# A change to a kernel

A Trainium2 kernel in Tile. Each change is traced through the code before it is run; then its result is given, and at the end why.

## The inputs

From the reference program:

~~~python
D_MODEL = 1024
BATCH = 1
SEQ = 1024
DEPTH = 1
CHUNK = 64
N_META = 16
Q_BLOCK = 128
N_PAD = Q_BLOCK - N_META
PREFIX = N_PAD + N_META
MIX_WIDTH = D_MODEL
RET_HEADS = 4
RET_DV = (MIX_WIDTH // 2) // RET_HEADS
RET_DK = RET_DV // 2
FOX_HEADS = 8
FOX_DH = (MIX_WIDTH // 2) // FOX_HEADS
D_FF = 2816
CONV_W = 3
ROPE_BASE = 10000.0
EPS = 1e-6
NEG = -1e30
RET_QK = RET_HEADS * RET_DK
RET_V = RET_HEADS * RET_DV
FOX_W = FOX_HEADS * FOX_DH
SPLIT_POINTS = (RET_QK, 2 * RET_QK, 2 * RET_QK + RET_V, 2 * RET_QK + 2 * RET_V,
                2 * RET_QK + 2 * RET_V + FOX_W, 2 * RET_QK + 2 * RET_V + 2 * FOX_W,
                2 * RET_QK + 2 * RET_V + 3 * FOX_W)
IN_WIDTH = 2 * RET_QK + 2 * RET_V + 3 * FOX_W + FOX_HEADS
kernel_name = "hymba_retention_fox_convffn_block"
_drawn_inputs = setup_inputs
def setup_inputs(seed: int = 0) -> dict:
    key = jax.random.key(seed)
    ks = jax.random.split(key, 13)
    f32 = jnp.float32
    return {
        "x": jax.random.normal(ks[0], (BATCH, SEQ, D_MODEL), f32),
        "meta_tokens": jax.random.normal(ks[1], (N_META, D_MODEL), f32),
        "attn_norm_g": 1.0 + 0.02 * jax.random.normal(ks[2], (DEPTH, D_MODEL), f32),
        "w_in": jax.random.normal(ks[3], (DEPTH, D_MODEL, IN_WIDTH), f32) * D_MODEL ** -0.5,
        "fox_forget_b": jax.random.uniform(ks[4], (DEPTH, FOX_HEADS), f32, 1.0, 5.0),
        "ret_norm_g": 1.0 + 0.02 * jax.random.normal(ks[5], (DEPTH, RET_V), f32),
        "w_out": jax.random.normal(ks[6], (DEPTH, MIX_WIDTH, D_MODEL), f32) * MIX_WIDTH ** -0.5,
        "ffn_norm_g": 1.0 + 0.02 * jax.random.normal(ks[7], (DEPTH, D_MODEL), f32),
        "w_up": jax.random.normal(ks[8], (DEPTH, D_MODEL, 2 * D_FF), f32) * D_MODEL ** -0.5,
        "conv_w": jax.random.normal(ks[9], (DEPTH, CONV_W, D_FF), f32) * CONV_W ** -0.5,
        "conv_b": 0.02 * jax.random.normal(ks[10], (DEPTH, D_FF), f32),
        "w_down": jax.random.normal(ks[11], (DEPTH, D_FF, D_MODEL), f32) * D_FF ** -0.5,
        "final_norm_g": 1.0 + 0.02 * jax.random.normal(ks[12], (D_MODEL,), f32),
    }
def setup_inputs(seed=0):
    import zlib
    import numpy as np
    out = dict(_drawn_inputs(seed))
    spreads = {}
    factors = {'attn_norm_g': 2.919,
     'ret_norm_g': 6.514,
     'ffn_norm_g': 4.136,
     'conv_b': 6.086,
     'final_norm_g': 2.891}
    for name, (base, spread) in spreads.items():
        noise = np.random.default_rng([zlib.crc32(name.encode()), seed]).standard_normal(out[name].shape)
        drawn = base * np.exp(spread * noise) if base else spread * noise
        out[name] = __import__('jax').numpy.asarray(drawn.astype(out[name].dtype))
    for name, factor in factors.items():
        out[name] = (out[name] * factor).astype(out[name].dtype)
    return out
~~~

## The kernel

This version passes the check below. Parts that the changes do not touch are left out, as marked.

~~~python
from contextlib import ExitStack, nullcontext
import numpy as np
import concourse.bass as bass
import concourse.tile as tile
from concourse import mybir
from concourse.bass import bass_isa
from concourse._compat import with_exitstack
F32 = mybir.dt.float32
F32R = mybir.dt.float32r
AF = mybir.ActivationFunctionType
ALU = mybir.AluOpType
PSUM = bass.MemoryType.PSUM
DRAM = bass.MemoryType.DRAM
P = 128
NM = 16
NF = 1024
NT = NM + NF
Q0 = 14
NQ = NT - Q0
KT = 8
NH_R = 4
NH_F = 8
NFT = 22
EPS = 1e-6
NEG = -1e30
CH_T = [(0, 346), (346, 348), (694, 346)]
CH_Q = [(0, 342), (342, 342), (684, 342)]
TT = [(0, NM)] + [(NM + P * j, P) for j in range(8)]
KTILES = [(P * j, min(P, NT - P * j)) for j in range(9)]
S_AG, S_FG, S_LG, S_RG = 0, 8, 16, 24
S_CW, S_CB, S_FB, S_END = 28, 94, 116, 124
FX = {}
# ... lines 33 to 41 left out
CHUNKS = [(14, 242), (256, 256), (512, 256), (768, 272)]
CW = 272
XG = [0, NM + 256, NM+512, NM+768, NT]
# ... lines 45 to 51 left out
RV = 3
# ... lines 53 to 57 left out
RB = 2
# ... lines 59 to 71 left out
SUME = [255, 0, 0]
OUTE = [127, 8, 66]
@with_exitstack
def tile_hymba_block(ctx, tc, xt, wrv0, wrv1, wft, wout, wup, wdn, small, cst, rope, dtab, out):
    nc = tc.nc
    act, dve, pool, pe, sp = nc.scalar, nc.vector, nc.gpsimd, nc.tensor, nc.sync
    def f(t):
        return t.bitcast(F32)
    def mk(es, name, bufs=1, **kw):
        return es.enter_context(tc.tile_pool(name=name, bufs=bufs, reuse_waits="tile", **kw))
    cp = mk(ctx, "const")
    dr = ctx.enter_context(tc.tile_pool(name="dram", bufs=1, space=DRAM))
    eps_ = ExitStack()
    pj = mk(eps_, "psj", 3, space=PSUM)
    pq = mk(eps_, "psq", 3, space=PSUM)
    pv = mk(eps_, "psv", 2, space=PSUM)
    names = {id(pj): "psj", id(pq): "psq", id(pv): "psv"}
    mix_d = [dr.tile([P, NQ], F32, name=f"mix{k}") for k in range(KT)]
    def bank(pl):
        n = names[id(pl)]
        return pl.tile([P, 512], F32, tag=n, name=n)
    sm = cp.tile([P, S_END], F32, name="sm")
    idf = cp.tile([P, P], F32, name="idf")
# ... lines 95 to 106 stand in the diff
    def rstd(d, n, src, scale, pl):
        pc, fc = (104, 10) if n == NT else (114, 9)
        ps = bank(pl)
        for c in range(fc):
            pe.matmul(ps[:pc, c:c + 1], lhsT=src[:, c::fc], rhs=ones, start=True, stop=True)
        r = cp.tile([P, 10], F32, tag="rst", name="rst", bufs=2)
        act.activation(r[:pc, :fc], ps[:pc, :fc], AF.Sqrt, bias=epsc[:pc], scale=scale)
        dve.reciprocal(r[:pc, :fc], r[:pc, :fc])
        sp.dma_start(d.rearrange("o (p c) -> (o p) c", c=fc), r[:pc, :fc])
    sp_ = mk(ctx, "st", 2)
    wa = ExitStack()
    xp = mk(wa, "xp")
    xh = xp.tile([P, KT, NT], F32R, name="xh")
    xl = xp.tile([P, KT, NT], F32R, name="xl")
    rb = xp.tile([P, NT], F32, name="rb")
    wf = mk(wa, "wf", 2)
    wge = ExitStack()
    wg = mk(wge, "wg", 2)
    def stage(nm, dt=F32):
        return sp_.tile([P, NT], dt, tag="st", name=nm)
    def load_ft(name, eng_lo, after=None):
        off = FX[name]
        hs, ls = [], []
        for half in range(2):
            raw = wf.tile([P, 520], F32, tag="raw", name="f_raw", bufs=RB)[:, :512]
            with tc.issue_after(after.ins) if after is not None else nullcontext():
                sp.dma_start(raw, wft[:, off + half * 512:off + (half + 1) * 512])
            h = wg.tile([P, 4, P], F32R, tag="fh", name="f_hi")
            l = wg.tile([P, 4, P], F32R, tag="fl", name="f_lo")
            split(h, l, raw.rearrange("p (a b) -> p a b", b=P), eng_lo)
            hs.append(h)
            ls.append(l)
        return hs, ls
    def proj_t(unit, chunks, t0):
        hs, ls = unit
        pss = [bank(pj) for _ in chunks]
        for k in range(KT):
            w_h, w_l = hs[k // 4][:, k % 4, :], ls[k // 4][:, k % 4, :]
# ... lines 145 to 149 left out
    def proj_n(wt, k, ps, t0, c0, w):
        w_h, w_l = wt[k]
# ... lines 152 to 155 left out
    def load_rv(p, wr, pool_, k):
        w = RVW[p]
        raw = pool_.tile([P, 520], F32, tag="raw", name="rv_raw", bufs=RV)
        sp.dma_start(raw[:, :w], (wrv0, wrv1)[p][:, k * w:(k + 1) * w])
        h = wr.tile([P, 520], F32R, tag="rh", name="rv_hi", bufs=8)
        l = wr.tile([P, 520], F32R, tag="rl", name="rv_lo", bufs=8)
        split(h[:, :w], l[:, :w], raw[:, :w], (dve if RVE == "dve" or (RVE == "mix" and k % 2) else pool) if p == 0 else (dve, pool)[W1[k]])
        return h, l
    def forget_gates(bb, z):
        n = 9 * NH_F
        zf = z.rearrange("p a b -> p (a b)")
        t1, t2, t3, t4 = [bb.tile([P, n], F32, tag=f"fg{i}", name=f"fg{i}") for i in range(4)]
        dve.scalar_tensor_tensor(t1, zf, -1.0, zf, op0=ALU.mult, op1=ALU.max)
        act.activation(t1, t1, AF.Exp, scale=-1.0)
        dve.tensor_scalar(t2, t1, 1.0, None, op0=ALU.add)
        dve.tensor_scalar(t3, t2, -1.0, None, op0=ALU.add)
        dve.tensor_scalar(t4, t3, 0.0, None, op0=ALU.is_equal)
        act.activation(t2, t2, AF.Ln)
        dve.tensor_tensor(t2, t2, t4, op=ALU.add)
        dve.tensor_tensor(t3, t3, t4, op=ALU.add)
        dve.reciprocal(t3, t3)
        dve.tensor_tensor(t1, t1, t3, op=ALU.mult)
        dve.tensor_tensor(t1, t1, t2, op=ALU.mult)
        dve.tensor_scalar(t2, zf, 0.0, None, op0=ALU.min)
        dve.tensor_tensor(t2, t2, t1, op=ALU.subtract)
        tri = bb.tile([P, 2 * P], F32, tag="tri", name="tri")
        sp.dma_start(tri, cst[:, P:3 * P])
        ps = bank(pq)
        pe.matmul(ps[:, :n], lhsT=tri[:, :P], rhs=t2, start=True, stop=True)
        pe.matmul(ps[:, n:2 * n], lhsT=tri[:, P:], rhs=t2, start=True, stop=True)
        cs = bb.tile([P, n], F32, tag="fg3", name="cs")
        cp_ = bb.tile([P, n], F32, tag="fg1", name="cp")
        dve.tensor_scalar(cs, ps[:, :n], -1.0, None, op0=ALU.mult)
        dve.tensor_copy(cp_, ps[:, n:2 * n])
        for j in range(1, 8):
            c = slice(NH_F * j, NH_F * (j + 1))
# ... lines 192 to 201 stand in the diff
        dts = []
        for s in range(2):
            dt = bk.tile([P, 514], F32, tag="dt", name="dt", bufs=2)
            sp.dma_start(dt, dtab[2 * p + s])
            dts.append(dt)
        rss = [bb.tile([P, P], F32, tag="rs", name="rs", bufs=2) for _ in range(2)]
        r2s = [None, None]
        if p == 0:
            z = bk.tile([P, 9, NH_F], F32, tag="z", name="z")
            pool.memset(z, 200.0)
        ev = [0]
        for b in range(4):
            T0 = NM + 256 * b
            js = ([0] if b == 0 else []) + [2 * b + 1, 2 * b + 2]
            g0, g1 = TT[js[0]][0], T0 + 256
            qs = Q0 if b == 0 else T0
            nq_ = g1 - qs
            nqs, nks, vns = {}, {}, {}
            rj = rts[max(i for i in range(len(rts)) if XT[i] <= js[-1])]
            for j in js:
                t0, r = TT[j]
                tb = bk.tile([P, 384], F32, tag="ropet", name="ropet", bufs=3)
                sp.dma_start(tb[:r], rope[p, :r, j * 384:(j + 1) * 384])
                if ps_first is not None and b == 0:
                    ps = ps_first[0][j]
                else:
                    ps = bank(pj)
                    for k in range(KT):
                        proj_n(wt, k, ps, t0, 0, rw)
                y = bk.tile([P, 4, 2, 32], F32, tag="ry", name="ry", bufs=2)
                act.activation(y[:r].rearrange("p a b c -> p (a b c)"), ps[:r, :256], AF.Copy, scale=rj[:r, j:j + 1])
# ... lines 233 to 254 left out
            for nm in ("ka", "qa", "ql", "kb", "qb"):
                ops[nm] = bk.tile([P, CW], F32R, tag=nm, name=nm, bufs=2)
                def src(j, r):
# ... lines 258 to 261 left out
                for j in js:
                    t0, r = TT[j]
# ... lines 264 to 269 left out
            for j in js:
                t0, r = TT[j]
# ... lines 272 to 284 left out
            for s in range(2):
                h = 2 * p + s
                k2, q2, ql = ops["ka" if s == 0 else "kb"], ops["qa" if s == 0 else "qb"], ops["ql"]
# ... lines 288 to 290 left out
                for (j, q_) in keys:
                    t0, r = TT[j]
# ... lines 293 to 305 left out
                po = bank(pv)
# ... lines 307 to 312 left out
                for i, (j, q_) in enumerate(keys):
                    r = TT[j][1]
                    n = g1 - q_
                    o_ = po[:, q_ - qs:nq_]
# ... lines 317 to 321 left out
                if b < 3:
# ... lines 323 to 328 left out
                    R = rss[s]
                    tmp = bb.tile([P, P], F32, tag="rtmp", name="rtmp", bufs=1)
# ... lines 331 to 344 left out
        def fin():
            for s in range(2):
# ... lines 347 to 349 left out
                if RP[p]:
                    rs_ = bb.tile([P, NQ], F32, tag="rss", name="rss")
                    pool.partition_all_reduce(rs_, sq, P, bass_isa.ReduceOp.add)
                    sp.dma_start(ro_d[h], rs_[0:1, :])
                    r = cp.tile([P, 10], F32, tag="rst", name="rst", bufs=2)
                    ro2 = ro_d[h].rearrange("o (p c) -> (o p) c", c=9)
                    sp.dma_start(r[:114, :9], ro2)
                    act.activation(r[:114, :9], r[:114, :9], AF.Sqrt, bias=epsc[:114], scale=1.0 / P)
                    dve.reciprocal(r[:114, :9], r[:114, :9])
                    sp.dma_start(ro2, r[:114, :9])
                else:
                    rstd(ro_d[h], NQ, sq, 1.0 / P, pv)
                if p == 1:
                    sp.dma_start(mix_d[h], ots[s])
            if p == 0:
                forget_gates(bb, z)
        return fin, ots
    eg = ExitStack()
    gp = mk(eg, "gp", 2, side="right")
    ra = ExitStack()
    wr = mk(ra, "wr")
    bk = mk(ra, "bk")
    sp.dma_start(sm, small)
    pool.memset(ones, 1.0)
    pool.memset(epsc, EPS)
    warm = cp.tile([P, 1], F32, name="warm")
    act.activation(warm, ones, AF.Sqrt)
    xs_ = ExitStack()
    xsp = mk(xs_, "xsp", 3)
    acc = stage("acc")
    XW = max(b - a for a, b in zip(XG, XG[1:]))
    lx = []
    wt0 = []
    zt = xsp.tile([P, 640], F32R, name="zt")
# ... lines 384 to 390 stand in the diff
        c0, c1 = XG[gi], XG[gi + 1]
        n = c1 - c0
        xs = xsp.tile([P, XW], F32, tag="xs", name="xs", bufs=XB)[:, :n]
        lx.append(sp.dma_start(xs, xt[:, k * NT + c0:k * NT + c1]))
        if gi == 0:
            wt0.append(load_rv(0, wr, xsp, k))
        g = sm[:, S_AG + k:S_AG + k + 1]
        act.activation(xh[:, k, c0:c1], xs, AF.Copy, scale=g)
        dve.scalar_tensor_tensor(xl[:, k, c0:c1], xs, g, f(xh)[:, k, c0:c1], op0=ALU.mult, op1=ALU.subtract)
        if k == 0:
            act.activation(acc[:, c0:c1], xs, AF.Square)
        else:
            sq = xsp.tile([P, XW], F32, tag="sqx", name="sq", bufs=2)[:, :n]
            if XS[gi] == 0:
                dve.tensor_tensor(sq, xs, xs, op=ALU.mult)
            elif XS[gi] == 1:
                pool.tensor_tensor(sq, xs, xs, op=ALU.mult)
            else:
                act.activation(sq, xs, AF.Square)
            (dve if XAD[gi] == 0 else pool).tensor_tensor(acc[:, c0:c1], acc[:, c0:c1], sq, op=ALU.add)
    def rt_cols(tiles, dst, c0):
        ps = bank(pv)
        for i, (t0, r) in enumerate(tiles):
            m = min(P, NT - t0)
            pe.matmul(ps[:m, i:i + 1], lhsT=acc[:, t0:t0 + m], rhs=ones, start=True, stop=True)
        n = len(tiles)
        parts = [(P, 0, n)] if tiles[-1][0] + P <= NT else [(P, 0, n - 1), (tiles[-1][1], n - 1, n)]
        for m, i, e in parts:
            r_ = dst[:m, c0 + i:c0 + e]
            act.activation(r_, ps[:m, i:e], AF.Sqrt, bias=epsc[:m], scale=1.0 / 1024)
            dve.reciprocal(r_, r_)
    for k in range(KT):
        load_x(k, 0)
        if k == KT - 1:
            rt_cols(TT[:3], rts[0], 0)
        for j in range(3):
            proj_n(wt0, k, ps_first[0][j], TT[j][0], 0, 264)
        for j in range(3):
            proj_n(wt0, k, ps_first[1][j], TT[j][0], 264, 256)
    for gi in range(1, len(rts)):
        for k in range(KT):
            load_x(k, gi)
        rt_cols(TT[XT[gi]:XT[gi + 1]], rts[gi], XT[gi])
    sp.dma_start(idf, cst[:, 0:P])
    dve.tensor_copy(idr, idf)
    ro_d = [dr.tile([1, NQ], F32, name=f"ro{h}") for h in range(4)]
    def norms():
        for i, r in enumerate(rts):
            dve.tensor_copy(r9[:, XT[i]:XT[i + 1]], r[:, XT[i]:XT[i + 1]])
        rb_d = dr.tile([1, NT], F32, name="rb_d")
        ps = bank(pv)
        pe.transpose(ps[:9, :P], r9, idf)
        act.copy(rT, ps[:9, :P])
# ... lines 444 to 455 stand in the diff
    mixg_d = [dr.tile([P, NQ], F32, name=f"mixg{h}") for h in range(7)]
    def gate(h, gt, o, late=False):
        for ps, (a, n) in zip(proj_t(load_ft(f"rg{h}", (dve, pool)[GL[h]], lx[-1] if h == 0 else None), CH_Q, Q0), CH_Q):
            dve.tensor_tensor(gt[:, a:a + n], ps[:, :n], rb[:, Q0 + a:Q0 + a + n], op=ALU.mult)
        act.activation(gt, gt, AF.Silu)
        if late:
            sp.dma_start(o, ro_d[h].to_broadcast([P, NQ]))
            dve.tensor_tensor(gt, gt, o, op=ALU.mult)
            sp.dma_start(o, mix_d[h])
        dve.scalar_tensor_tensor(gt, gt, sm[:, S_RG + h:S_RG + h + 1], o, op0=ALU.mult, op1=ALU.mult)
        sp.dma_start(mixg_d[h] if late else mix_d[h], gt)
    def scale_rows(k):
        raw, rc = stage("sraw")[:, :NQ], stage("src")[:, :NQ]
        sp.dma_start(raw, mix_d[k])
        sp.dma_start(rc, ro_d[k].to_broadcast([P, NQ]))
        dve.tensor_tensor(raw, raw, rc, op=ALU.mult)
        sp.dma_start(mixg_d[k], raw)
    gate(0, stage("gate")[:, :NQ], ots[0])
# ... lines 474 to 520 stand in the diff
            raws[u] = []
            for hf in range(2):
                raw = wf.tile([P, 520], F32, tag="raw", name="f_raw", bufs=RB)[:, :512]
                sp.dma_start(raw, wft[:, off + hf * 512:off + (hf + 1) * 512])
                raws[u].append(raw)
    def w_split(u):
        if u < len(units_w):
            wts[u] = []
            for raw in raws.pop(u):
                h = wg.tile([P, 4, P], F32R, tag="fh", name="f_hi")
# ... lines 531 to 771 stand in the diff
                ma = mk(so, "ma")
# ... lines 773 to 798 stand in the diff
    pj = mk(ctx, "psj", 3, space=PSUM)
    pq = mk(ctx, "psq", 3, space=PSUM)
    pv = mk(ctx, "psv", 2, space=PSUM)
    names.update({id(pj): "psj", id(pq): "psq", id(pv): "psv"})
    fh = ExitStack()
    hp = mk(fh, "hp", side="right")
    hss = [hp.tile([P, 2, NQ], F32R, name=f"hs{d}") for d in range(KT)]
    wo = mk(so, "wo")
    acc2 = wo.tile([P, NQ], F32, name="acc2")
    for d in range(KT):
        raw = wo.tile([P, 1024], F32, tag="raw", name="wo_raw", bufs=2)
        sp.dma_start(raw, wout[d])
        wh = wo.tile([P, 1024], F32R, tag="uh", name="wo_h", bufs=2)
        wl = wo.tile([P, 1024], F32R, tag="ul", name="wo_l", bufs=2)
        split(wh, wl, raw, pool)
        pss = [bank(pj if d % 2 == 0 else pq) for _ in CH_Q]
        for k in range(KT):
            for i, (w_, hl) in enumerate(((wh, 0), (wh, 1), (wl, 0))):
                for ps, (a, n) in zip(pss, CH_Q):
                    pe.matmul(ps[:, :n], lhsT=w_[:, k * P:(k + 1) * P], rhs=ms[k][hl][:, a:a + n],
                              start=(k == 0 and i == 0), stop=(k == KT - 1 and i == 2))
        for ps, (a, n) in zip(pss, CH_Q):
            dve.tensor_tensor(H[d][:, a:a + n], ps[:, :n], H[d][:, a:a + n], op=ALU.add)
        g = sm[:, S_FG + d:S_FG + d + 1]
        act.activation(hss[d][:, 0, :], H[d], AF.Copy, scale=g)
        dve.scalar_tensor_tensor(hss[d][:, 1, :], H[d], g, f(hss[d])[:, 0, :], op0=ALU.mult, op1=ALU.subtract)
        if d == 0:
            act.activation(acc2, H[d], AF.Square)
        else:
            sq = wo.tile([P, NQ], F32, tag="sq3", name="sq3", bufs=2)
            act.activation(sq, H[d], AF.Square)
            (pool if d < 6 else dve).tensor_tensor(acc2, acc2, sq, op=ALU.add)
# ... lines 831 to 837 left out
    def up(ft):
        hs, ls = [], []
        for half in range(2):
            raw = wu.tile([P, 1024], F32, tag="raw", name="u_raw", bufs=1)
# ... lines 842 to 856 left out
        at = fw.tile([P, NQ], F32, tag="at", name="at")
        for ps, (a, n) in zip(pa, CH_Q):
# ... lines 859 to 864 left out
        act.activation(ca, ca, AF.Silu, bias=sm[:, S_CB + ft:S_CB + ft + 1])
# ... lines 866 to 869 left out
        for ps, (a, n) in zip(pb, chb):
# ... lines 871 to 881 left out
    def down(sts, c0, n, d):
        ps = bank(pq)
        for i, (u, wh, wl) in enumerate(sts):
            w_h, w_l = wh[:, d * P:(d + 1) * P], wl[:, d * P:(d + 1) * P]
# ... lines 886 to 890 left out
    prev = []
# ... lines 892 to 921 left out
    for ci, (c0, n) in enumerate(FCH):
        ac = es.tile([P, 512], F32, tag="ac", name="ac3")[:, :n]
        for d in range(KT):
# ... lines 925 to 928 left out
            else:
                sq = es.tile([P, 512], F32, tag="sq4", name="sq4", bufs=4)[:, :n]
                act.activation(sq, hsl, AF.Square)
                last = (pool if SUME[ci] & (1 << d) else dve).tensor_tensor(ac, ac, sq, op=ALU.add)
        ps = bank(pj)
# ... lines 934 to 939 left out
        pr = bank(pv)[:, :n]
# ... lines 941 to 945 left out
        if ci in (0, len(FCH) - 1):
# ... lines 947 to 964 left out
        for j, (t0, r) in enumerate(TT):
# ... lines 966 to 982 left out
def _pack(inputs):
# ... lines 984 to 991 left out
    base = {"rg": 1024, "fq": 1536, "fk": 2048, "fv": 2560}
# ... lines 993 to 997 left out
    sm = np.concatenate([v(a["attn_norm_g"][0]), v(a["ffn_norm_g"][0]), v(a["final_norm_g"]), v(a["ret_norm_g"][0])]
# ... lines 999 to 1016 left out
~~~

## The check

Each version is built for the chip and then run in the instruction-level simulator with its race detector on. The run must end, and the outputs must be finite and agree with the reference within bounds. A version can fail by a data race, a semaphore race, a deadlock, NaN or inf, wrong values, a read of memory that it has not written, or a refusal by the build. The simulator fills memory that was never written with NaN and refuses most reads of bytes that still belong to an earlier tile. Tile gives a tile its slot at its first write; tiles of one tag take their slots in the order in which the code first writes them, while other ready work may be reordered; a deadlock over slots is found when the kernel is built.

## Change 1, to the kernel above

~~~diff
--- before.py
+++ after.py
@@ -95,12 +95,10 @@
     idr = cp.tile([P, P], F32R, name="idr")
     ones = cp.tile([P, 1], F32, name="ones")
     epsc = cp.tile([P, 1], F32, name="epsc")
-    c_d = dr.tile([9, NH_F * P], F32, name="c_d")
+    c_d = dr.tile([3, 9 * NH_F * P], F32, name="c_d")
     rts = [cp.tile([P, 9], F32, name=f"rts{i}") for i in range(len(XG) - 1)]
-    rtk = cp.tile([P, 9], F32, name="rtk")
     r9 = cp.tile([P, 9], F32, name="r9")
     rT = cp.tile([9, P], F32, name="rT")
-    rT2 = cp.tile([9, P], F32, name="rT2")
     def split(hi, lo, src, eng_lo):
         act.copy(hi, src)
         eng_lo.tensor_tensor(lo, src, f(hi), op=ALU.subtract)
@@ -192,10 +190,15 @@
             dve.tensor_tensor(cp_[:, c], cp_[:, c], cp_[:, NH_F * (j - 1):NH_F * j], op=ALU.add)
         dve.tensor_tensor(cs[:, NH_F:], cs[:, NH_F:], cp_[:, :n - NH_F], op=ALU.subtract)
         pst = bank(pq)
-        pe.transpose(pst[:n, :P], cs, idf)
-        ct = bb.tile([P, 2 * P], F32, tag="tri", name="ct")[:n, :P]
-        act.copy(ct, pst[:n, :P])
-        sp.dma_start(c_d.rearrange("j (h p) -> (j h) p", p=P), ct)
+        ct = bb.tile([P, 2 * P], F32, tag="tri", name="ct")
+        for i in range(3):
+            c_ = bb.tile([P, n], F32R, tag="fg0", name="cpc")
+            dve.tensor_copy(c_, cs)
+            if i < 2:
+                dve.tensor_tensor(cs, cs, f(c_), op=ALU.subtract)
+            pe.transpose(pst[:n, :P], f(c_), idf)
+            act.copy(ct[:n, :P], pst[:n, :P])
+            sp.dma_start(c_d[i:i + 1, :].rearrange("o (r p) -> (o r) p", p=P), ct[:n, :P])
     def retention(p, wt, ps_first):
         rw = RVW[p] - 256
         ots = [gp.tile([P, NQ], F32, tag="g", name="ot") for _ in range(2)]
@@ -384,7 +387,6 @@
     pool.memset(f(zt), 0.0)
     for _ in range(WARM):
         pe.matmul(bank(pv), lhsT=zt[:, 0:P], rhs=zt[:, P:], start=True, stop=True)
-    pool.memset(rT2, 0.0)
     pool.memset(r9, 0.0)
     ps_first = ([bank(pj) for _ in range(3)], [bank(pq) for _ in range(3)])
     def load_x(k, gi):
@@ -444,12 +446,6 @@
         sp.dma_start(rb_d[:, 0:NM], rT[0:1, 0:NM])
         sp.dma_start(rb_d[:, NM:].rearrange("o (j p) -> (o j) p", p=P), rT[1:9, :])
         sp.dma_start(rb, rb_d.to_broadcast([P, NT]))
-        sp.dma_start(rT2[0:8, :], rb_d[:, 0:NF].rearrange("o (j p) -> (o j) p", p=P))
-        sp.dma_start(rT2[8:9, 0:NM], rb_d[:, NF:])
-    def norms_k():
-        ps = bank(pv)
-        pe.transpose(ps[:, :9], rT2, idf[:9, :9])
-        act.copy(rtk, ps[:, :9])
     xs_.close()
     bb = mk(ra, "bb")
     fin, ots = retention(0, wt0, ps_first)
@@ -474,47 +470,51 @@
     fin()
     wt1 = [load_rv(1, wr, bb, k) for k in range(KT)]
     gate(1, stage("gate")[:, :NQ], ots[1])
-    norms_k()
     retention(1, wt1, None)[0]()
     for k in range(2):
         scale_rows(k)
-    for h in (2, 3):
-        gt, o = [gp.tile([P, NQ], F32, tag="g", name=n) for n in ("gate", "aux")]
-        gate(h, gt, o, True)
     ra.close()
     wge.close()
     eg.close()
     eps_.close()
     ef = ExitStack()
-    pS, pT, pO, pj = (mk(ef, n, 2, space=PSUM) for n in ("psS", "psT", "psO", "psD"))
+    pS = mk(ef, "psS", 3, space=PSUM)
+    pO, pj = (mk(ef, n, 2, space=PSUM) for n in ("psO", "psD"))
+    pT = mk(ef, "psT", 1, space=PSUM)
     names.update({id(pS): "psS", id(pT): "psT", id(pO): "psO", id(pj): "psD"})
     fa = ExitStack()
     fp = mk(fa, "fp", 1, side="right")
     wg = mk(wa, "wx", 4)
-    NS = 1152
-    qrs = [fp.tile([P, P], F32R, name=f"qr{i}") for i in range(4)]
-    for t in qrs:
-        pool.memset(f(t), 0.0)
+    HS = (slice(0, 64), slice(64, P))
     m7 = []
-    mtri = fp.tile([P, P], F32R, name="mtri")
-    mrem = fp.tile([P, NM], F32R, name="mrem")
+    msk = fp.tile([P, P], F32R, name="msk")
     mk_ = stage("mk")
-    mb_ = mk_[:, P + NM:P + 2 * NM]
-    pool.memset(mk_[:, 0:P + 2 * NM], 0.0)
-    pool.affine_select(mk_[:, 0:P], mk_[:, 0:P], pattern=[[-1, P]], compare_op=ALU.is_ge, fill=NEG, base=0,
-                       channel_multiplier=1)
-    pool.affine_select(mk_[:, P:P + NM], mk_[:, P:P + NM], pattern=[[-1, NM]], compare_op=ALU.is_ge, fill=NEG, base=0,
-                       channel_multiplier=1)
-    pool.affine_select(mb_, mb_, pattern=[[-1, NM]], compare_op=ALU.is_ge, fill=NEG, base=-NM, channel_multiplier=1)
-    pool.affine_select(mb_, mb_, pattern=[[0, NM]], compare_op=ALU.is_ge, fill=0.0, base=-NM, channel_multiplier=1)
-    dve.tensor_tensor(mrem, mk_[:, P:P + NM], mb_, op=ALU.add)
-    dve.tensor_copy(mtri, mk_[:, 0:P])
-    class Pair:
-        pass
-    pairs = [Pair() for _ in range(4)]
-    units_w = [f"{n}{p}" for p in range(4) for n in ("fq", "fk", "fv")]
-    raws = {}
-    wts = {}
+    pool.memset(mk_[:, :P], 0.0)
+    pool.affine_select(mk_[:, :P], mk_[:, :P], pattern=[[1, P]], compare_op=ALU.is_ge, fill=NEG, base=0,
+                       channel_multiplier=-1)
+    dve.tensor_copy(msk, mk_[:, :P])
+    k1, kB, q1, qB, qm = [[fp.tile([P, NT], F32R, name=f"{n}{s}") for s in range(2)]
+                          for n in ("k1", "kB", "q1", "qB", "qm")]
+    one3 = fp.tile([3, NT], F32, name="one3")
+    pool.memset(one3, 1.0)
+    for s in range(2):
+        o = 64 - 64 * s
+        pool.memset(f(kB[s])[o:o + 32], 1.0)
+        pool.memset(f(kB[s])[o + 32:o + 64], 0.0)
+        for t in (qB[s], qm[s]):
+            pool.memset(f(t)[o:o + 64], 0.0)
+            sp.dma_start(f(t)[o:o + 3], one3)
+    vaH = [fp.tile([P, 9, 3, 64], F32R, name=f"vaH{i}") for i in range(2)]
+    vaL = [fp.tile([P, 9, 3, 64], F32R, name=f"vaL{i}") for i in range(2)]
+    for i in range(2):
+        pool.memset(f(vaH[i])[:, :, 1, :], 1.0)
+        pool.memset(f(vaL[i])[:, :, 1, :], 0.0)
+    mxs = [fp.tile([P, 9, 3], F32, name=f"mx{i}") for i in range(2)]
+    for t in mxs:
+        pool.memset(t, NEG)
+    md = [dr.tile([2, 9 * P], F32, name=f"md{i}") for i in range(2)]
+    units_w = ["fq0", "fk0", "fv0", "fq1", "fk1", "fv1", "rg2", "fq2", "fk2", "fv2", "rg3", "fq3", "fk3", "fv3"]
+    raws, wts, qst, kst = {}, {}, {}, {}
     def w_dma(u):
         if u < len(units_w):
             off = FX[units_w[u]]
@@ -531,241 +531,233 @@
                 l = wg.tile([P, 4, P], F32R, tag="fl", name="f_lo")
                 split(h, l, raw.rearrange("p (a b) -> p a b", b=P), dve)
                 wts[u].append((h, l))
-    def q_half(pr, s):
-        h_, o_ = (slice(0, 64), slice(64, P)) if s == 0 else (slice(64, P), slice(0, 64))
-        qh = fp.tile([P, NT], F32R, tag="q2h", name="q2h", bufs=3)
-        ql = fp.tile([P, NT], F32R, tag="q2l", name="q2l", bufs=3)
-        act.copy(qh[h_], pr.qst[h_])
-        dve.tensor_tensor(ql[h_], pr.qst[h_], f(qh)[h_], op=ALU.subtract)
-        sp.dma_start(f(qh)[o_], f(qh)[h_])
-        sp.dma_start(f(ql)[o_], f(ql)[h_])
-        pr.q[s] = (qh, ql)
-    def k_half(pr, s):
-        h_, o_ = (slice(0, 64), slice(64, P)) if s == 0 else (slice(64, P), slice(0, 64))
-        k2 = fp.tile([P, NT], F32R, tag="k2", name="k2", bufs=3)
-        act.copy(k2[h_], pr.kst[h_])
-        dve.tensor_tensor(k2[o_], pr.kst[h_], f(k2)[h_], op=ALU.subtract)
-        pr.k[s] = k2
-    def dense(hooks):
-        w_dma(0)
-        w_split(0)
-        u = 0
-        for p in range(4):
-            pr = pairs[p]
-            pr.q, pr.k = [None, None], [None, None]
-            for nm in ("q", "k"):
-                w_dma(u + 1)
-                st = stage(f"{nm}st")
-                for ci, (a, n) in enumerate(CH_T):
-                    ps = bank(pj)
-                    for k in range(KT):
-                        w_h, w_l = (t[:, k % 4, :] for t in wts[u][k // 4])
-                        for i, (w_, x_) in enumerate(((w_h, xh), (w_h, xl), (w_l, xh))):
-                            pe.matmul(ps[:, :n], lhsT=w_, rhs=x_[:, k, a:a + n],
-                                      start=(k == 0 and i == 0), stop=(k == KT - 1 and i == 2))
-                            yield 5
-                    if nm == "q":
-                        dve.scalar_tensor_tensor(st[:, a:a + n], ps[:, :n], 0.125, rb[:, a:a + n],
-                                                 op0=ALU.mult, op1=ALU.mult)
-                    else:
-                        dve.tensor_tensor(st[:, a:a + n], ps[:, :n], rb[:, a:a + n], op=ALU.mult)
-                    if ci == 0:
-                        w_split(u + 1)
-                if nm == "q":
-                    pr.qst = st
-                    q_half(pr, 0)
-                    if p == 0 or free[p - 1]:
-                        q_half(pr, 1)
-                    else:
-                        hooks.append(lambda pr=pr: q_half(pr, 1))
+    def v_tiles(vst, p):
+        for g0 in (0, 4, 8):
+            js = range(g0, min(9, g0 + 4))
+            r = KTILES[g0][1]
+            T = bank(pT)
+            for j in js:
+                pe.transpose(T[:r, (j - g0) * P:(j - g0 + 1) * P], vst[:, P * j:P * j + r], idf)
+            src = T[:r, :len(js) * P].rearrange("p (j s e) -> p j s e", s=2, e=64)
+            hi, lo = vaH[p % 2][:r, g0:g0 + len(js), 0::2, :], vaL[p % 2][:r, g0:g0 + len(js), 0::2, :]
+            act.copy(hi, src)
+            dve.tensor_tensor(lo, src, f(hi), op=ALU.subtract)
+    def gate_tail(h, gt):
+        act.activation(gt, gt, AF.Silu)
+        o = stage("aux")[:, :NQ]
+        sp.dma_start(o, ro_d[h].to_broadcast([P, NQ]))
+        dve.tensor_tensor(gt, gt, o, op=ALU.mult)
+        sp.dma_start(o, mix_d[h])
+        dve.scalar_tensor_tensor(gt, gt, sm[:, S_RG + h:S_RG + h + 1], o, op0=ALU.mult, op1=ALU.mult)
+        sp.dma_start(mixg_d[h], gt)
+    def dense():
+        for u, nm in enumerate(units_w):
+            kind, i_ = nm[:2], int(nm[2])
+            w_dma(u + 1)
+            chunks = CH_Q if kind in ("fq", "rg") else CH_T
+            t0 = Q0 if kind in ("fq", "rg") else 0
+            if kind in ("fq", "fk"):
+                st = fp.tile([P, NT], F32, tag=kind, name=kind)
+                (qst if kind == "fq" else kst)[i_] = st
+            else:
+                st = stage("vst" if kind == "fv" else "gate")
+                st = st[:, :NQ] if kind == "rg" else st
+            for ci, (a, n) in enumerate(chunks):
+                ps = bank(pj)
+                for k in range(KT):
+                    w_h, w_l = (t[:, k % 4, :] for t in wts[u][k // 4])
+                    for i, (w_, x_) in enumerate(((w_h, xh), (w_h, xl), (w_l, xh))):
+                        pe.matmul(ps[:, :n], lhsT=w_, rhs=x_[:, k, t0 + a:t0 + a + n],
+                                  start=(k == 0 and i == 0), stop=(k == KT - 1 and i == 2))
+                        yield 160
+                rbs = rb[:, t0 + a:t0 + a + n]
+                if kind == "fq":
+                    dve.scalar_tensor_tensor(st[:, t0 + a:t0 + a + n], ps[:, :n], 0.125, rbs, op0=ALU.mult, op1=ALU.mult)
                 else:
-                    pr.kst = st
-                    k_half(pr, 0)
-                    if p == 0 or free[p - 1]:
-                        k_half(pr, 1)
-                    else:
-                        hooks.append(lambda pr=pr: k_half(pr, 1))
-                u += 1
-            w_dma(u + 1)
-            va = fp.tile([P, 9, 2, P], F32R, tag="va", name="va", bufs=2)
-            pool.memset(f(va)[:, 8, :, :], 0.0)
-            for g0 in (0, 4, 8):
-                ps = bank(pj)
-                js = range(g0, min(9, g0 + 4))
-                for j in js:
-                    t0, r = KTILES[j]
-                    c = (j - g0) * P
-                    for k in range(KT):
-                        w_h, w_l = (t[:, k % 4, :] for t in wts[u][k // 4])
-                        for i, (w_, x_) in enumerate(((w_h, xh), (w_l, xh), (w_h, xl))):
-                            pe.matmul(ps[:r, c:c + P], lhsT=x_[:, k, t0:t0 + r], rhs=w_,
-                                      start=(k == 0 and i == 0), stop=(k == KT - 1 and i == 2))
-                            yield 2
-                for j in js:
-                    r = KTILES[j][1]
-                    c = (j - g0) * P
-                    sc = rtk[:r, j:j + 1]
-                    for s in range(2):
-                        v = ps[:r, c + 64 * s:c + 64 * s + 64]
-                        hi = va[:r, j, s, 64 * s:64 * s + 64]
-                        act.activation(hi, v, AF.Copy, scale=sc)
-                        dve.scalar_tensor_tensor(va[:r, j, s, 64 - 64 * s:P - 64 * s], v, sc, f(hi),
-                                                 op0=ALU.mult, op1=ALU.subtract)
-                if g0 == 0:
+                    dve.tensor_tensor(st[:, a:a + n], ps[:, :n], rbs, op=ALU.mult)
+                if ci == 0:
                     w_split(u + 1)
-            pr.v = va
-            u += 1
-    ORDER = (7, 0, 6, 1, 5, 2, 4, 3)
-    units = []
-    for p in range(4):
-        units += [(p, 0, j) for j in ORDER] + [(p, 0, 8)] + [(p, 1, j) for j in ORDER]
-    st_ = {}
-    def bias_rows(d, n, h):
-        sp.dma_start(d[:, 0:NM], c_d[0:1, h * P:h * P + NM].to_broadcast([n, NM]))
-        sp.dma_start(d[:, NM:].rearrange("p (j c) -> p j c", c=P),
-                     c_d[1:9, h * P:(h + 1) * P].unsqueeze(0).to_broadcast([n, 8, P]))
-    def load_bias(p, s):
-        pr = pairs[p]
-        if s == 0:
-            pr.b = [None, None]
-            pr.br = fp.tile([P, NT], F32, tag="br", name="br")
-            for i in range(2):
-                bias_rows(pr.br[16 * i:16 * i + 16], 16, 2 * p + i)
-        pr.b[s] = fp.tile([P, NT], F32, tag="bias", name="bias", bufs=2)
-        bias_rows(pr.b[s], P, 2 * p + s)
-    def blocks(w):
-        return [(a, min(512, w - a)) for a in range(0, w, 512)]
-    def part_a(u):
-        p, s, j = u
-        pr = pairs[p]
-        rem = j == 8
-        R, w = (32, NT) if rem else (P, P * (j + 1))
-        S = fp.tile([P, NS], F32, tag="S", name="S", bufs=3)
-        if rem:
-            for i in range(2):
-                for hl in range(2):
-                    pool.tensor_copy(qrs[2 * i + hl][:, 16 * i:16 * i + 16], f(pr.q[i][hl])[:, NF:NT])
-            pool.memset(S[0:32, NT:], 0.0)
-        nm = fp.tile([P, 4], F32, tag="nm", name="nm", bufs=6)
-        bs = blocks(w)
-        prev = 3.0e38
-        for bi, (a, n) in enumerate(bs):
+            if kind == "fv":
+                v_tiles(st, i_)
+                yield 1100
+            elif kind == "rg":
+                gate_tail(i_, st)
+    def prep_k(h):
+        p, s = divmod(h, 2)
+        h_, o_ = HS[s], HS[1 - s]
+        act.copy(kB[s][h_], kst[p][h_])
+        dve.tensor_tensor(k1[s][o_], kst[p][h_], f(kB[s])[h_], op=ALU.subtract)
+        sp.dma_start(f(k1[s])[h_], f(kB[s])[h_])
+        o = 64 - 64 * s
+        cd = c_d.rearrange("i (j h p) -> i j h p", h=NH_F, p=P)
+        sp.dma_start(f(kB[s])[o:o + 3, 0:NM], cd[:, 0, h, 0:NM])
+        sp.dma_start(f(kB[s])[o:o + 3, NM:].rearrange("i (j p) -> i j p", p=P), cd[:, 1:9, h, :])
+    def prep_q(h):
+        p, s = divmod(h, 2)
+        h_, o_ = HS[s], HS[1 - s]
+        c = slice(Q0, NT)
+        act.copy(q1[s][h_, c], qst[p][h_, c])
+        sp.dma_start(f(qm[s])[h_, c], f(q1[s])[h_, c])
+        dve.tensor_tensor(qB[s][h_, c], qst[p][h_, c], f(q1[s])[h_, c], op=ALU.subtract)
+        sp.dma_start(f(q1[s])[o_, c], f(q1[s])[h_, c])
+    def max_step(h, j):
+        s = h % 2
+        t0, R = KTILES[j]
+        q_ = Q0 if j == 0 else 0
+        w = min(NT, P * j + P)
+        for ci, a in enumerate(range(0, w, 512)):
+            n = min(512, w - a)
+            last = a + n == w
             ps = bank(pS)
-            last = bi == len(bs) - 1
-            if rem:
-                seq = [(qrs[2 * i + hl], pr.k[i][:, a:a + n]) for i in range(2) for hl in range(2)]
+            pe.matmul(ps[:R - q_, :n], lhsT=qm[s][:, t0 + q_:t0 + R], rhs=kB[s][:, a:a + n], start=True, stop=not last)
+            if last:
+                pe.matmul(ps[:R - q_, n - R:n], lhsT=msk[:, q_:R], rhs=idr[:, :R], start=False, stop=True)
+            dve.tensor_reduce(mxs[s][:R - q_, j, ci:ci + 1], ps[:R - q_, :n], axis=mybir.AxisListType.X, op=ALU.max)
+    def max_end(h):
+        s = h % 2
+        mf = fp.tile([P, 9], F32, tag="mf", name="mf", bufs=2)
+        dve.tensor_reduce(mf, mxs[s], axis=mybir.AxisListType.X, op=ALU.max)
+        m2 = fp.tile([P, 2, 9], F32R, tag="m2", name="m2", bufs=2)
+        dve.tensor_scalar(m2[:, 0, :], mf, -1.0, None, op0=ALU.mult)
+        dve.scalar_tensor_tensor(m2[:, 1, :], mf, -1.0, f(m2)[:, 0, :], op0=ALU.mult, op1=ALU.subtract)
+        return m2
+    def max_rows(h, m2):
+        s = h % 2
+        T = bank(pT)
+        pe.transpose(T[:18, :P], f(m2).rearrange("p a b -> p (a b)"), idf)
+        mr = fp.tile([18, P], F32, tag="mr", name="mr", bufs=2)
+        act.copy(mr, T[:18, :P])
+        sp.dma_start(md[s].rearrange("i (j p) -> (i j) p", p=P), mr)
+        o = 64 - 64 * s + 3
+        sp.dma_start(f(qB[s])[o:o + 2, Q0:P], md[s][:, 0:P - Q0])
+        sp.dma_start(f(qB[s])[o:o + 2, P:NT], md[s][:, P:NT])
+    def head_units(h):
+        us = []
+        for ci, (qs, qn) in enumerate(CHUNKS):
+            cur, w = [], 0
+            for i, (t0, r) in enumerate(KTILES):
+                if t0 >= qs + qn:
+                    break
+                q0 = max(qs, t0)
+                n = qs + qn - q0
+                if w + n > 512:
+                    us.append((h, ci, cur))
+                    cur, w = [], 0
+                cur.append((i, q0, n, w))
+                w += n
+            us.append((h, ci, cur))
+        return us
+    units = [u for h in range(NH_F) for u in head_units(h)]
+    NU = len(units) // NH_F
+    pt, po_ = {}, {}
+    def part_s(t):
+        h, ci, parts = units[t]
+        s = h % 2
+        ps = bank(pS)
+        pf = fp.tile([P, 512], F32, tag="pf", name="pf", bufs=3)
+        P2 = fp.tile([P, 2, 512], F32R, tag="P2", name="P2", bufs=4)
+        spans = []
+        for (i, q0, n, off) in parts:
+            t0, r = KTILES[i]
+            diag = q0 < t0 + r
+            for e, (k_, q_) in enumerate(((k1, q1), (kB, qB))):
+                pe.matmul(ps[:r, off:off + n], lhsT=k_[s][:, t0:t0 + r], rhs=q_[s][:, q0:q0 + n],
+                          start=(e == 0), stop=(e == 1 and not diag))
+            if diag:
+                m = t0 + r - q0
+                pe.matmul(ps[:r, off:off + m], lhsT=idr[:, :r], rhs=msk[:, q0 - t0:r], start=False, stop=True)
+            if spans and spans[-1][0] == r:
+                spans[-1][2] = off + n
             else:
-                seq = [(pr.q[s][hl][:, P * j:P * j + P], pr.k[s][:, a:a + n]) for hl in range(2)]
-            for i, (l_, r_) in enumerate(seq):
-                pe.matmul(ps[:, :n], lhsT=l_, rhs=r_, start=(i == 0), stop=(not last and i == len(seq) - 1))
-            if last:
-                m_ = n if rem else P
-                pe.matmul(ps[:, n - m_:n], lhsT=idr, rhs=mrem if rem else mtri, start=False, stop=True)
-            bias = pr.br if rem else pr.b[s]
-            dve.tensor_tensor_reduce(out=S[:R, a:a + n], in0=ps[:R, :n], in1=bias[:R, a:a + n], scale=-1.0,
-                                     scalar=prev, op0=ALU.add, op1=ALU.min, accum_out=nm[:R, bi:bi + 1])
-            prev = nm[:R, bi:bi + 1]
-        sm_ = fp.tile([P, 2], F32, tag="sums", name="sums", bufs=4)
-        act.activation(S[:R, :w], S[:R, :w], AF.Exp, scale=-1.0, bias=prev, accum_out=sm_[:R, 0:1])
-        st_[u] = (S, sm_, R, w)
-    def part_n(u):
-        S, sm_, R, w = st_[u]
-        dve.reciprocal(sm_[:R, 1:2], sm_[:R, 0:1])
-        pool.tensor_scalar(S[:R, :w], S[:R, :w], sm_[:R, 1:2], 1.0, op0=ALU.mult, op1=ALU.mult)
-    def part_b(u):
-        p, s, j = u
-        S, sm_, R, w = st_[u]
-        pts = []
-        n_p = 9 if j == 8 else j + 1
-        per = 9 if j == 8 else 4
-        for g0 in range(0, n_p, per):
-            ii = range(g0, min(n_p, g0 + per))
-            T = bank(pT)
-            for i in ii:
-                pe.transpose(T[:, (i - g0) * R:(i - g0 + 1) * R], S[:R, P * i:P * i + P], idf[:R, :R])
-            n = len(ii) * R
-            ph = fp.tile([P, 512], F32R, tag="ph", name="ph", bufs=3)
-            pl = fp.tile([P, 512], F32R, tag="pl", name="pl", bufs=3)
-            act.copy(ph[:, :n], T[:, :n])
-            dve.tensor_tensor(pl[:, :n], T[:, :n], f(ph)[:, :n], op=ALU.subtract)
-            pts += [(ph[:, (i - g0) * R:(i - g0 + 1) * R], pl[:, (i - g0) * R:(i - g0 + 1) * R]) for i in ii]
-        st_[u] = pts
-    obank = {}
-    def collect(p, s, ps, c0, n, o0):
-        pr = pairs[p]
-        h_, x_ = (slice(0, 64), slice(64, P)) if s == 0 else (slice(64, P), slice(0, 64))
-        if not hasattr(pr, "o"):
-            pr.o = fp.tile([P, NQ], F32, tag="o", name="o")
-            pr.n = 0
-        tmp = fp.tile([P, 512], F32, tag="otmp", name="otmp", bufs=2)
-        act.copy(tmp[h_, :n], ps[x_, c0:c0 + n])
-        dve.tensor_tensor(pr.o[h_, o0:o0 + n], ps[h_, c0:c0 + n], tmp[h_, :n], op=ALU.add)
-        pr.n += n
+                spans.append([r, off, off + n])
+        for r, a, b in spans:
+            act.activation(pf[:r, a:b], ps[:r, a:b], AF.Exp)
+        for r, a, b in spans:
+            act.copy(P2[:r, 0, a:b], pf[:r, a:b])
+        pt[t] = (P2, pf, spans)
+    def part_d(t):
+        P2, pf, spans = pt[t]
+        for r, a, b in spans:
+            dve.tensor_tensor(P2[:r, 1, a:b], pf[:r, a:b], f(P2)[:r, 0, a:b], op=ALU.subtract)
+    o_t = {}
+    def part_v(t):
+        h, ci, parts = units[t]
+        p, s = divmod(h, 2)
+        qs, qn = CHUNKS[ci]
+        P2 = pt.pop(t)[0]
+        last_u = t + 1 == len(units) or units[t + 1][:2] != (h, ci)
+        if (h, ci) not in po_:
+            po_[h, ci] = bank(pO)
+        po = po_[h, ci]
+        for x, (i, q0, n, off) in enumerate(parts):
+            r = KTILES[i][1]
+            vH = vaH[p % 2][:r, i, s:s + 2, :].rearrange("p a b -> p (a b)")
+            vL = vaL[p % 2][:r, i, s:s + 2, :].rearrange("p a b -> p (a b)")
+            fin = last_u and x == len(parts) - 1
+            for e, (v_, P_) in enumerate(((vH, 0), (vH, 1), (vL, 0))):
+                pe.matmul(po[:, q0 - qs:qn], lhsT=v_, rhs=P2[:r, P_, off:off + n],
+                          start=(i == 0 and e == 0), stop=(fin and e == 2))
+        if not last_u:
+            return
+        h_, o_ = HS[s], HS[1 - s]
+        if p not in o_t:
+            o_t[p] = fp.tile([P, NQ], F32, tag="o", name="o")
+        o = o_t[p]
+        c = slice(qs - Q0, qs - Q0 + qn)
+        dve.reciprocal(o[h_, c], po[o_, :qn])
+        dve.tensor_tensor(o[h_, c], po[h_, :qn], o[h_, c], op=ALU.mult)
         if p == 3:
-            act.copy(m7[0][h_, o0:o0 + n], pr.o[h_, o0:o0 + n])
-            dve.tensor_tensor(m7[1][h_, o0:o0 + n], pr.o[h_, o0:o0 + n], f(m7[0])[h_, o0:o0 + n], op=ALU.subtract)
-        elif pr.n == 2 * NQ:
-            sp.dma_start(mixg_d[4 + p], pr.o)
-    def part_c(u):
-        p, s, j = u
-        pr = pairs[p]
-        pts = st_.pop(u)
-        if j == 8:
-            ps = bank(pO)
-            for ss in range(2):
-                for i, hl in enumerate(pts):
-                    for e, t in enumerate(hl):
-                        pe.matmul(ps[:, 16 * ss:16 * ss + 16], lhsT=pr.v[:, i, ss, :], rhs=t[:, 16 * ss:16 * ss + 16],
-                                  start=(i == 0 and e == 0), stop=(i == 8 and e == 1))
-            for ss in range(2):
-                collect(p, ss, ps, 16 * ss, 16, NF - Q0)
-            return
-        g = j // 4
-        if (p, s, g) not in obank:
-            obank[p, s, g] = [bank(pO), 0]
-        ob = obank[p, s, g]
-        ps = ob[0]
-        c = (j % 4) * P
-        for i, hl in enumerate(pts):
-            for e, t in enumerate(hl):
-                pe.matmul(ps[:, c:c + P], lhsT=pr.v[:, i, s, :], rhs=t,
-                          start=(i == 0 and e == 0), stop=(i == j and e == 1))
-        ob[1] += 1
-        if ob[1] == 4:
-            q0 = Q0 if g == 0 else 0
-            collect(p, s, ps, q0, 512 - q0, 512 * g + q0 - Q0)
+            act.copy(m7[0][h_, c], o[h_, c])
+            dve.tensor_tensor(m7[1][h_, c], o[h_, c], f(m7[0])[h_, c], op=ALU.subtract)
+        elif s == 1 and ci == 3:
+            sp.dma_start(mixg_d[4 + p], o)
     def load_m(k, m):
         raw = f(m)[:, 1, :]
         sp.dma_start(raw, mixg_d[k])
-        split(m[:, 0, :], m[:, 1, :], raw, dve)
+        split(m[:, 0, :], m[:, 1, :], raw, pool)
         ms.append((m[:, 0, :], m[:, 1, :]))
     ms = []
     ENG = {mybir.EngineType.PE, mybir.EngineType.DVE, mybir.EngineType.Activation, mybir.EngineType.Pool}
-    PERIOD = 17
-    hooks = []
-    free = [False] * 4
-    dn = dense(hooks)
-    NDENSE = KT * 3 * (5 * 6 + 2 * 9)
+    LAG = 3
     so = ExitStack()
+    dn = dense()
+    done = [0]
+    def run(upto):
+        while done[0] < upto:
+            c = next(dn, 0)
+            if c == 0:
+                done[0] = 1 << 60
+            done[0] += c
+    U = KT * 9 * 160
+    V = U + 1100
+    GOAL = [2 * U + V + 5 * U // 8, 4 * U + V, 4 * U + 2 * V + 3 * U // 4, 7 * U + 2 * V, 7 * U + 3 * V + 3 * U // 4,
+            10 * U + 3 * V, 1 << 50]
+    SPLIT = (3, 3, 4, 4, 5, 6, 7, 8, 9)
     with tc.manual_schedule(engines=ENG):
-        done = 0
-        def run(n):
-            nonlocal done
-            end = done + n
-            while done < end:
-                c = next(dn, 0)
-                if c == 0:
-                    return
-                done += c
-        load_bias(0, 0)
-        run(NDENSE)
-        for t in range(len(units) + 3):
-            p, at = divmod(t, PERIOD)
-            if p < 3:
-                want = NDENSE + p * NDENSE + (at + 1) * NDENSE // PERIOD
-                run((want - done) // 2)
-            elif p == 3 and at == 0:
-                run(1 << 30)
+        w_dma(0)
+        w_split(0)
+        run(2 * U)
+        prep_k(0)
+        prep_q(0)
+        for j in range(9):
+            run(2 * U + V * (j + 2) // 12)
+            max_step(0, j)
+        run(2 * U + V * 11 // 12)
+        m2 = max_end(0)
+        prep_k(1)
+        prep_q(1)
+        run(2 * U + V)
+        max_rows(0, m2)
+        run(GOAL[0])
+        for t in range(len(units) + LAG):
+            h, at = divmod(t, NU)
+            if h < 6:
+                want = GOAL[h] + (GOAL[h + 1] - GOAL[h]) * (at + 1) // NU if h < 5 else (
+                    GOAL[5] + V * (at + 1) // NU)
+                mid = (done[0] + want) // 2
+                run(mid)
+            elif h == 6 and at == 0:
+                run(1 << 50)
                 wa.close()
                 hl_ = mk(ctx, "hl")
                 H = [hl_.tile([P, NQ], F32, name=f"H{d}") for d in range(KT)]
@@ -773,26 +765,28 @@
                 m7 += [stage("m7h", F32R)[:, :NQ], stage("m7l", F32R)[:, :NQ]]
                 for d in range(KT):
                     sp.dma_start(H[d], xt[:, d * NT + Q0:(d + 1) * NT])
-            if p == 3 and at in (3, 5, 7, 9, 11, 13, 15):
+            if h in (6, 7) and at in (2, 5, 8, 11) and len(ms) < 7:
                 load_m(len(ms), ma.tile([P, 2, NQ], F32R, tag="m", name="m_sp", bufs=7))
-            if 0 <= t - 2 < len(units):
-                part_b(units[t - 2])
             if t < len(units):
-                part_a(units[t])
-                if at == 0:
-                    load_bias(p, 1)
-                if at == 8:
-                    free[p] = True
-                    while hooks:
-                        hooks.pop(0)()
-                if at == 12 and p < 3:
-                    load_bias(p + 1, 0)
-            if p < 3:
-                run(want - done)
+                part_s(t)
+                if h < 7:
+                    if at == 0 and h > 0:
+                        prep_k(h + 1)
+                    if at == 1 and h > 0:
+                        prep_q(h + 1)
+                    for j in range(9):
+                        if SPLIT[j] == at:
+                            max_step(h + 1, j)
+                    if at == SPLIT[8]:
+                        m2 = max_end(h + 1)
+                    if at == SPLIT[8] + 1:
+                        max_rows(h + 1, m2)
             if 0 <= t - 1 < len(units):
-                part_n(units[t - 1])
-            if t - 3 >= 0:
-                part_c(units[t - 3])
+                part_d(t - 1)
+            if h < 6:
+                run(want)
+            if t - LAG >= 0:
+                part_v(t - LAG)
     ms.append(m7)
     fa.close()
     ef.close()
~~~

### Trace

**Step 1. Inventory, in diff order.**
- Constants: `c_d` becomes `[3, 9216]`; `rtk` and `rT2` go.
- `forget_gates`: three F32R pieces `c_` on tag `fg0`, three transposes through `pst` and `ct`, three stores.
- `zt` area: the memset of `rT2` goes.
- `norms`: the loads of `rT2` and `norms_k` go.
- After retention: the late gates for heads 2 and 3 move into `dense`. PSUM becomes psS 3, psO 2, psD 2, psT 1.
- New `fp` tiles: `msk`, `k1/kB/q1/qB/qm`, `one3`, `vaH/vaL`, `mxs`, and DRAM `md`.
- `dense` now yields 160 after each matmul; new `prep_k`, `prep_q`, `max_*`, `part_s/d/v`.
- Main loop: new budget `U`, `V`, `GOAL`, `SPLIT`, `LAG = 3`.

**Step 2. Forget rows.** `c_` takes `fg0`, last held by `t1`, whose last reader precedes `cs`. Each pass copies `cs`, subtracts, transposes into `pst[:72, :128]`, copies to `ct[:72]` and stores 72 x 128 = 9216 elements into one `c_d` row. The reader `cd[:, 1:9, h, :]` is 3 x 8 x 128, matching `NM:` = 1024 columns. Every row read is written.

**Step 3. Score algebra.** For s = 0, o = 64. `kB` rows 64-66 hold the pieces of c, rows 67-95 hold 1.0, and rows 96-127 hold 0. `qB` rows 64-66 are 1 from `one3`, rows 67-68 take minus the maximum, and the rest are 0. `k1·q1` gives (k_hi + k_lo)·q_hi, and `kB·qB` gives k_hi·q_lo + c - m. `qm` has zeros at rows 67 on, so the ones do not enter the maximum. The algebra is right.

**Step 4. Maximum tiles.** For j = 0, R - q_ = 114, and `md[:, 0:114]` feeds `qB[.., 14:128]`. For j = 3, w = 512 is one block. For j = 8, w = 1040 gives blocks 512, 512, 16, and the mask lands on columns 0:16. Three columns of `mxs` suffice, and unused ones hold NEG from the memset. 18 rows of `m2` match `md`'s (2 x 9) x 128.

**Step 5. Units and PSUM groups.** `head_units` gives 1, 2, 3 and 7 units, so NU = 13. The last unit packs tiles 6, 7, 8 with widths 272, 144, 16, which is 432 columns. Each part's group ends before the next part's `start` in that bank. The Trainium skill says such a start clears bits and not data, so finished parts survive. `po` starts only at i = 0, which spans all `qn` columns; later parts add on subsets. Banks: 3 + 2 + 2 + 1 = 8.

**Step 6. Space.** In `fp`, with 32-byte rounding: ten tiles 41600, `one3` 4160, `msk` 512, `vaH/vaL` 27648, fq and fk 8320, `pf` 6144, `P2` 16384, `o` 4128, small ones about 1600; 110496. `xp` is 70720, `wf` 4160, `wx` 16384, `st` 8320, constants about 2592. The sum is 212672 against about 208 KiB = 212992. It fits narrowly, as far as the printed tiles show.

**Step 7. Does the first `prep_k` find `kst[0]` complete?** The main block runs:
`run(2 * U)`, then `prep_k(0)`.
`U = KT * 9 * 160` = 11520. One unit of `dense` has 3 chunks x 8 k x 3 products = 72 yields of 160, also 11520. So `run(2 * U)` pulls exactly 144 values: `done[0]` reaches 23040 and `while done[0] < upto` stops.

Yields 1-72 belong to `fq0`, and 73-144 to `fk0`. Yield 144 stands directly after the matmul with ci = 2, k = 7, i = 2. The generator is suspended there. The evacuation stands below the k loop:
`dve.tensor_tensor(st[:, a:a + n], ps[:, :n], rbs, op=ALU.mult)`.
For chunks (0, 346) and (346, 348) it has been issued, because yields 97 and 121 resumed past it. For chunk (694, 346) it comes only on the 145th `next`.

`fq0`'s third chunk was evacuated when yield 73 was fetched, so `prep_q(0)` is not affected.

**Step 8. What does `prep_k(0)` read?** `act.copy(kB[s][h_], kst[p][h_])` covers all 1040 columns of partitions 0-63, with 694:1040 included. `kst[0]` is the first tile of tag `fk` in the new pool `fp`. No memset touches it, and its only writers are the three evacuations. So 346 columns are read before any instruction has written them. Those bytes lie in a fresh or formerly used region.

Could Tile put the evacuation first? Dependencies follow the traced order; the later write becomes a write after this read, so it is held behind it. The block is also under `manual_schedule`. Nothing printed between the two lines pulls the generator again, and the next call, `run(2 * U + V * (j + 2) // 12)`, comes after `prep_k(0)` and `prep_q(0)`.

**Step 9. Do later heads share this?** At the end of head 0, `GOAL[1] = 4 * U + V` also ends exactly on `fk1`'s last yield. But at h = 1, at = 0, `run(mid)` advances before `part_s` and `prep_k(2)`, so the evacuation is issued first. `prep_k(1)` comes after `run(2 * U + V * 11 // 12)`, which is past it. The fault is confined to head 0.

**Step 10. Remaining places.** `fq2` first overwrites its tag near 5U + U/3 + 2V; `prep_q(3)` is issued at about 5.0U + 2V, so the single slot does not lock. `v_tiles` runs before `yield 1100`, so `vaH[0]` is complete by the end of `run(2 * U + V)`, before use. `gate` and `aux` use the two `st` slots, and `vst` has been transposed by then. `load_m` is called seven times, after each `mixg_d` is written.

**Step 11. Weighing.** The unwritten read of `kst[0][:, 694:1040]` depends only on a count, so it occurs on every schedule, and it is met before head 0's first score. Wrong values or NaN would only follow from it. The forecast is a failure by a read of memory not written by this tile.

Verdict before the run: it reads memory that it has not written, or goes out of bounds (chance of passing: 4 in 100).

### Result

The version read memory that it had not written, or went out of bounds.

~~~text
RuntimeError: Attempt to read data for sbuf tensor fk_3078 (id: 517) accessed memory that's potentially conflicting with
  - xs_566 (line 395, id: 105)
  - rtmp_2598 (line 333, id: 432)
  - sl_2841 (line 303, id: 469)
~~~

## Trying a fix

Steps 7 and 8 found this: `fk_3078` is `kst[0]`, tag `fk`, and its unwritten columns 694:1040 still belong to the earlier tiles `xs_566`, `rtmp_2598` and `sl_2841`. The repair must pull the 145th value before `prep_k(0)`; step 9 clears the later heads.

~~~diff
--- before.py
+++ after.py
@@ -737,5 +737,5 @@
         w_dma(0)
         w_split(0)
-        run(2 * U)
+        run(2 * U + 1)
         prep_k(0)
         prep_q(0)
~~~

The target 23041 makes `run` pull one more value, ending at 23200, so the evacuation of chunk (694, 346) is issued before `prep_k(0)`. The extra pull also starts `fv0`: `w_dma(3)`, whose raw slots `w_split(2)` has read, and one matmul into a `psD` bank. No tile is added, and later targets are cumulative. A second fault hidden by this early stop, in values or in head 0's rows, remains the main risk. Chance of passing: 84 in 100.

The patched version passed the check.

The run confirms the one-line patch and the later counts as they stand; it does not show any margin in them, and the patched version was not run on a chip. The patch cures the fault: the third evacuation now comes before its reader. It gives up no part of the change, only placing `w_dma(3)` and `fv0`'s first matmul ahead of `prep_k(0)`. No other printed place needs mending.

## Why change 1 failed

The rule is the check's: the simulator refuses most reads of bytes that still belong to an earlier tile, this `act.copy` among them. Tile takes the dependencies from the traced order, so an evacuation traced after a reader is held behind that read and cannot serve it. Before the change `k_half(pr, 0)` stood inside `dense`, after the chunk loop, so no budget could part it from the evacuations.

A chip would be harmed too (not run): the later write stays behind the read, so columns 694:1040 of head 0's `kB` and `k1` would be built from stale bytes.

The trace in hindsight. Steps 7 and 8 decided it, and their count holds. Step 2 says that each pass subtracts; the third does not, because of `if i < 2`, and this does no harm since nothing reads `cs` afterwards. Step 9's confinement to head 0 holds as well: at h = 1, `mid` exceeds `done[0]`. The tight space sum of step 6, 212672 bytes of about 208 KiB, counts only the printed tiles; the simulator was reached, so the build accepted the allocation. The slot question of step 10 is settled the same way, and the pass of the patched version bears out steps 3 to 5 for the checked inputs.

To carry over. When a Python generator emits instructions and is driven by a budget, check that it has been resumed past the last write that a consumer needs before that consumer is traced. A budget that stops on any yield before that write, here exactly on the unit's last yield before the PSUM evacuation, leaves the write unemitted.
